# Attention rope products moved one iteration ahead, and the output tail reorganised by row block

A Trainium2 kernel in raw Bass, reviewed for correctness before it was run.

## The reference

~~~python
import math
import jax, jax.numpy as jnp
from jax import lax
import numpy as np
D_MODEL = 2048
BATCH = 1
SEQ = 512
DEPTH = 1
N_META = 16
MIX_WIDTH = D_MODEL
RWKV_WIDTH = MIX_WIDTH // 2
RWKV_HEAD_DIM = 64
RWKV_HEADS = RWKV_WIDTH // RWKV_HEAD_DIM
RWKV_LORA_W = 64
RWKV_LORA_A = 64
RWKV_SHIFT_COLS = 3 * RWKV_WIDTH + RWKV_LORA_W + RWKV_LORA_A
RWKV_COLS = RWKV_SHIFT_COLS + RWKV_WIDTH
DIFF_WIDTH = MIX_WIDTH - RWKV_WIDTH
DIFF_HEAD_DIM = 64
DIFF_V_DIM = 2 * DIFF_HEAD_DIM
DIFF_HEADS = DIFF_WIDTH // DIFF_V_DIM
DIFF_COLS = 4 * DIFF_WIDTH
IN_COLS = RWKV_COLS + DIFF_COLS
ROPE_THETA = 10000.0
Q_BLOCK = 128
NORM_EPS = 1e-6
GN_EPS = 64e-5
SUBLN_EPS = 1e-5
kernel_name = "hymba_rwkv7_diffattn_hybrid"
def rms_norm(x, g, eps=NORM_EPS):
    xf = x.astype(jnp.float32)
    y = xf * lax.rsqrt(jnp.mean(xf * xf, axis=-1, keepdims=True) + eps)
    return (y * g.astype(jnp.float32)).astype(x.dtype)
def rope_tables(L):
    pos = jnp.arange(L, dtype=jnp.float32)
    inv_freq = ROPE_THETA ** (-jnp.arange(0, DIFF_HEAD_DIM, 2, dtype=jnp.float32) / DIFF_HEAD_DIM)
    ang = pos[:, None] * inv_freq[None, :]
    ang = jnp.concatenate([ang, ang], axis=-1)
    return jnp.cos(ang), jnp.sin(ang)
def apply_rope(x, cos, sin):
    half = x.shape[-1] // 2
    x1, x2 = x[..., :half], x[..., half:]
    rot = jnp.concatenate([-x2, x1], axis=-1)
    c = cos[None, :, None, :].astype(x.dtype)
    s = sin[None, :, None, :].astype(x.dtype)
    return x * c + rot * s
def rwkv7_branch(u, mu, w0, w_up, a0, a_up, k_k, k_a, r_k, gn_w, gn_b):
    Bn, L, _ = u.shape
    H, Dh, C = RWKV_HEADS, RWKV_HEAD_DIM, RWKV_WIDTH
    u_prev = jnp.pad(u, ((0, 0), (1, 0), (0, 0)))[:, :-1]
    u = u + (u_prev - u) * mu.astype(u.dtype)
    r = u[..., :C]
    k = u[..., C:2 * C]
    v = u[..., 2 * C:3 * C]
    wd = u[..., 3 * C:3 * C + RWKV_LORA_W]
    ad = u[..., 3 * C + RWKV_LORA_W:]
    w = -jax.nn.softplus(-(w0 + jnp.tanh(wd) @ w_up).astype(jnp.float32)) - 0.5
    decay = jnp.exp(-jnp.exp(w))
    a = jax.nn.sigmoid((a0 + ad @ a_up).astype(jnp.float32))
    hs = lambda t: t.reshape(Bn, L, H, Dh).astype(jnp.float32)
    r, k, v, decay, a = hs(r), hs(k), hs(v), hs(decay), hs(a)
    kk = k * k_k.reshape(H, Dh).astype(jnp.float32)
    kk = kk / jnp.maximum(jnp.sqrt(jnp.sum(kk * kk, axis=-1, keepdims=True)), 1e-12)
    k = k * (1.0 + (a - 1.0) * k_a.reshape(H, Dh).astype(jnp.float32))
    b = kk * a
    def step(S, inp):
        r_t, w_t, k_t, v_t, kk_t, b_t = inp
        sa = jnp.einsum('bhvk,bhk->bhv', S, -kk_t)
        S = S * w_t[:, :, None, :] + sa[..., None] * b_t[:, :, None, :] + v_t[..., None] * k_t[:, :, None, :]
        y = jnp.einsum('bhvk,bhk->bhv', S, r_t)
        return S, y
    tm = lambda t: jnp.moveaxis(t, 1, 0)
    S0 = jnp.zeros((Bn, H, Dh, Dh), jnp.float32)
    _, ys = lax.scan(step, S0, (tm(r), tm(decay), tm(k), tm(v), tm(kk), tm(b)))
    y = jnp.moveaxis(ys, 0, 1)
    mean = jnp.mean(y, axis=-1, keepdims=True)
    var = jnp.mean(jnp.square(y - mean), axis=-1, keepdims=True)
    y = ((y - mean) * lax.rsqrt(var + GN_EPS)).reshape(Bn, L, C)
    y = y * gn_w.astype(jnp.float32) + gn_b.astype(jnp.float32)
    bonus = jnp.sum(r * k * r_k.astype(jnp.float32)[None, None], axis=-1, keepdims=True) * v
    y = y + bonus.reshape(Bn, L, C)
    return y.astype(u.dtype)
def diff_attn_branch(q, k, v, cos, sin, lam_q1, lam_k1, lam_q2, lam_k2, subln_w, lambda_init):
    Bn, L, _ = q.shape
    H, Dh = DIFF_HEADS, DIFF_HEAD_DIM
    q = apply_rope(q.reshape(Bn, L, 2 * H, Dh), cos, sin).reshape(Bn, L, H, 2, Dh)
    k = apply_rope(k.reshape(Bn, L, 2 * H, Dh), cos, sin).reshape(Bn, L, H, 2, Dh)
    v = v.reshape(Bn, L, H, DIFF_V_DIM)
    lam = (jnp.exp(jnp.sum(lam_q1.astype(jnp.float32) * lam_k1.astype(jnp.float32)))
           - jnp.exp(jnp.sum(lam_q2.astype(jnp.float32) * lam_k2.astype(jnp.float32)))
           + lambda_init)
    scale = Dh ** -0.5
    bounds = [0] + list(range(N_META, L, Q_BLOCK)) + [L]
    outs = []
    for s, e in zip(bounds[:-1], bounds[1:]):
        qb = q[:, s:e]
        kb = k[:, :e]
        vb = v[:, :e]
        sc = jnp.einsum('bqhcd,bkhcd->bhcqk', qb, kb).astype(jnp.float32) * scale
        mask = jnp.arange(e)[None, :] <= jnp.arange(s, e)[:, None]
        sc = jnp.where(mask, sc, -jnp.inf)
        p = jax.nn.softmax(sc, axis=-1)
        attn = p[:, :, 0] - lam * p[:, :, 1]
        outs.append(jnp.einsum('bhqk,bkhd->bqhd', attn.astype(vb.dtype), vb))
    o = jnp.concatenate(outs, axis=1)
    o = rms_norm(o, subln_w, SUBLN_EPS) * (1.0 - lambda_init)
    return o.reshape(Bn, L, DIFF_WIDTH)
def setup_inputs(seed: int = 0) -> dict:
    key = jax.random.key(seed)
    ks = jax.random.split(key, 24)
    f32 = jnp.float32
    nrm = lambda k, shape, s: jax.random.normal(k, shape, f32) * s
    H, Dh = RWKV_HEADS, RWKV_HEAD_DIM
    return {
        "x": nrm(ks[0], (BATCH, SEQ, D_MODEL), 1.0),
        "meta_tokens": nrm(ks[1], (N_META, D_MODEL), 1.0),
        "pre_norm_w": 1.0 + nrm(ks[2], (DEPTH, D_MODEL), 0.05),
        "w_in": nrm(ks[3], (DEPTH, D_MODEL, IN_COLS), D_MODEL ** -0.5),
        "rwkv_mu": jax.random.uniform(ks[4], (DEPTH, RWKV_SHIFT_COLS), f32, 0.0, 1.0),
        "rwkv_w0": jax.random.uniform(ks[5], (DEPTH, RWKV_WIDTH), f32, -3.0, 1.0),
        "rwkv_w_up": nrm(ks[6], (DEPTH, RWKV_LORA_W, RWKV_WIDTH), 0.1),
        "rwkv_a0": nrm(ks[7], (DEPTH, RWKV_WIDTH), 0.1),
        "rwkv_a_up": nrm(ks[8], (DEPTH, RWKV_LORA_A, RWKV_WIDTH), 0.1),
        "rwkv_k_k": 0.85 + nrm(ks[9], (DEPTH, RWKV_WIDTH), 0.05),
        "rwkv_k_a": 1.0 + nrm(ks[10], (DEPTH, RWKV_WIDTH), 0.05),
        "rwkv_r_k": nrm(ks[11], (DEPTH, H, Dh), 0.1),
        "rwkv_gn_w": 1.0 + nrm(ks[12], (DEPTH, RWKV_WIDTH), 0.05),
        "rwkv_gn_b": nrm(ks[13], (DEPTH, RWKV_WIDTH), 0.01),
        "diff_lam_q1": nrm(ks[14], (DEPTH, DIFF_HEAD_DIM), 0.1),
        "diff_lam_k1": nrm(ks[15], (DEPTH, DIFF_HEAD_DIM), 0.1),
        "diff_lam_q2": nrm(ks[16], (DEPTH, DIFF_HEAD_DIM), 0.1),
        "diff_lam_k2": nrm(ks[17], (DEPTH, DIFF_HEAD_DIM), 0.1),
        "diff_subln_w": 1.0 + nrm(ks[18], (DEPTH, DIFF_V_DIM), 0.05),
        "w_out": nrm(ks[19], (DEPTH, MIX_WIDTH, D_MODEL), MIX_WIDTH ** -0.5),
        "post_norm_w": 1.0 + nrm(ks[20], (DEPTH, D_MODEL), 0.05),
    }
def reference(x, meta_tokens, pre_norm_w, w_in, rwkv_mu, rwkv_w0, rwkv_w_up, rwkv_a0, rwkv_a_up,
              rwkv_k_k, rwkv_k_a, rwkv_r_k, rwkv_gn_w, rwkv_gn_b, diff_lam_q1, diff_lam_k1,
              diff_lam_q2, diff_lam_k2, diff_subln_w, w_out, post_norm_w):
    Bn = x.shape[0]
    meta = jnp.broadcast_to(meta_tokens[None].astype(x.dtype), (Bn, N_META, D_MODEL))
    h = jnp.concatenate([meta, x], axis=1)
    L = h.shape[1]
    cos, sin = rope_tables(L)
    for layer in range(DEPTH):
        lambda_init = 0.8 - 0.6 * math.exp(-0.3 * layer)
        hn = rms_norm(h, pre_norm_w[layer])
        proj = hn @ w_in[layer]
        u_r = proj[..., :RWKV_SHIFT_COLS]
        g_r = proj[..., RWKV_SHIFT_COLS:RWKV_COLS]
        o = RWKV_COLS
        q_d = proj[..., o:o + DIFF_WIDTH]
        k_d = proj[..., o + DIFF_WIDTH:o + 2 * DIFF_WIDTH]
        v_d = proj[..., o + 2 * DIFF_WIDTH:o + 3 * DIFF_WIDTH]
        g_d = proj[..., o + 3 * DIFF_WIDTH:o + 4 * DIFF_WIDTH]
        y_r = rwkv7_branch(u_r, rwkv_mu[layer], rwkv_w0[layer], rwkv_w_up[layer], rwkv_a0[layer],
                           rwkv_a_up[layer], rwkv_k_k[layer], rwkv_k_a[layer], rwkv_r_k[layer],
                           rwkv_gn_w[layer], rwkv_gn_b[layer]) * jax.nn.silu(g_r)
        y_d = diff_attn_branch(q_d, k_d, v_d, cos, sin, diff_lam_q1[layer], diff_lam_k1[layer],
                               diff_lam_q2[layer], diff_lam_k2[layer], diff_subln_w[layer],
                               lambda_init) * jax.nn.silu(g_d)
        y = jnp.concatenate([y_r, y_d], axis=-1) @ w_out[layer]
        h = h + rms_norm(y, post_norm_w[layer])
    return h[:, N_META:]
_drawn_inputs = setup_inputs
def setup_inputs(seed=0):
    import zlib
    import numpy as np
    out = dict(_drawn_inputs(seed))
    spreads = {}
    factors = {'rwkv_k_k': 200.0,
     'rwkv_gn_b': 35.274,
     'diff_lam_q1': 200.0,
     'diff_subln_w': 9.322,
     'rwkv_a0': 4.271,
     'rwkv_k_a': 3.654,
     'rwkv_gn_w': 3.952,
     'diff_lam_q2': 3.097}
    for name, (base, spread) in spreads.items():
        noise = np.random.default_rng([zlib.crc32(name.encode()), seed]).standard_normal(out[name].shape)
        drawn = base * np.exp(spread * noise) if base else spread * noise
        out[name] = __import__('jax').numpy.asarray(drawn.astype(out[name].dtype))
    for name, factor in factors.items():
        out[name] = (out[name] * factor).astype(out[name].dtype)
    return out
~~~

## The kernel before

This version passed the check below.

Parts that the change does not touch are left out, as marked.

~~~python
import math
import numpy as np
import concourse.bass as bass
from concourse import mybir
from contextlib import ExitStack
F32 = mybir.dt.float32
F32R = mybir.dt.float32r
F16 = mybir.dt.float16
ALU = mybir.AluOpType
ACT = mybir.ActivationFunctionType
AX = mybir.AxisListType.X
P = 128
D = 2048
SEQ = 512
META = 16
L = SEQ + META
KT = D // P
RW = 1024
NP_ = RW // P
HD = 64
CH = 64
PAD = CH - META
TP = PAD + L
NC = TP // CH
TG = 5
TPX = TG * P
GC = 3
NG = NC // GC
UK = 4
UPT = KT // UK
RING = 4
AHEAD = 3
LORA_COL = 3 * RW
G_COL = LORA_COL + P
ATT_COL = G_COL + RW
TILE_COLS = {"rwkv": (RW, 2 * RW, 0, G_COL),
             "attn": (ATT_COL, ATT_COL + RW, ATT_COL + 2 * RW, ATT_COL + 3 * RW)}
FULL = {"rwkv": (True, True, True, False), "attn": (False, True, True, False)}
N_TILES = 1 + 4 * 2 * NP_
EDGE = 248
TURN = 512 - META - 3 * P
EPS, GN_EPS, SUB_EPS = 1e-6, 64e-5, 1e-5
LAM0 = 0.8 - 0.6 * math.exp(0.0)
C_DECAY = math.exp(-0.5)
NEG = -3.0e38
PC = {}
# ... lines 47 to 51 left out
N_PAR = _n
NORM_ORDER = (4, 0, 1, 2, 3)
# ... lines 54 to 79 left out
LEVELS = 6
# ... lines 81 to 87 left out
def hybrid_layer(nc, x, meta_tokens, pre_norm_w, w_in, rwkv_mu, rwkv_w0, rwkv_w_up, rwkv_a0, rwkv_a_up,
# ... lines 89 to 91 left out
    with ctx:
        def sb(name, shape, dt=F32):
            return ctx.enter_context(nc.sbuf_tensor(name, shape, dt))
        def sem(name):
            return ctx.enter_context(nc.semaphore(name))
# ... lines 97 to 121 left out
        ARENA = 16184
# ... lines 123 to 183 left out
        lam_in = carve("start", "lam_in", 4 * HD)
        lam_p = carve("start", "lam_p", HD)
        lam_s = carve("start", "lam_s", 4)
        norm_s = carve("start", "norm_s", 16)
        junk = carve("start", "junk", D)
        junk_d = carve("start", "junk_d", D)
        taken["attn"] = 2 * SEQ + 16
        cos_t = carve("attn", "cos_t", L)
        sin_t = carve("attn", "sin_t", L)
        q_rot = carve("attn", "q_rot", SEQ)
        kr = carve("attn", "kr", L)
        vt = carve("attn", "vt", TG * P)
        rt1 = carve("attn", "rt1", L)
        q_swap = carve("attn", "q_swap", SEQ)
        k_swap = carve("attn", "k_swap", L)
        prob = [carve("attn", f"prob{m}", L) for m in range(2)]
        attn_t = carve("attn", "attn_t", TG * P)
        o_sb = carve("attn", "o_sb", SEQ)
        o_sq = carve("attn", "o_sq", P)
        at_max = carve("attn", "at_max", 2)
        at_neg = carve("attn", "at_neg", 2)
        at_sum = carve("attn", "at_sum", 2)
        at_inv = carve("attn", "at_inv", 2)
        at_var = carve("attn", "at_var", 4)
        at_pow = carve("attn", "at_pow", 4)
        post_b = carve("end", "post_b", D)
        x_again = [carve("end", f"x_again{b}", D) for b in range(4)]
        sq_junk = carve("end", "sq_junk", SEQ)
        sq_sum = carve("end", "sq_sum", 16)
        sq_tot = carve("end", "sq_tot", 8)
        xin = big[:].rearrange("p (t d) -> p t d", t=4)
        ymix = big[:].rearrange("p (k t) -> p k t", k=KT)
        proj_out = xin
        def c32v(name):
            at, w = C32[name]
            return c32[:, at:at + w]
        def c16v(k):
            return c16[:, k * P:(k + 1) * P]
        ident, ident16 = c32v("ident"), c16v(0)
        inside = c16[:, (1 + LEVELS) * P:]
        level_masks = c16[:, P:(1 + LEVELS) * P].rearrange("p (l t) -> p l t", l=LEVELS)
        tiles = [ctx.enter_context(nc.psum_tensor(f"tile{b}", [P, 1024], F32)) for b in range(2)]
        ma = ctx.enter_context(nc.psum_tensor("ma", [P, 1024], F32))
        mb = ctx.enter_context(nc.psum_tensor("mb", [P, 1024], F32))
        S = {}
        def s(name):
            if name not in S:
                S[name] = sem(name)
            return S[name]
        arrived = [sem(f"arrived{b}") for b in range(RING)]
        block = ctx.enter_context(nc.Block())
        INV_AT, INV_SPAN, INV_STEPS = 12.5, 16.8, 15.19
        CHAIN_LAG, CHAIN_SPAN, CHAIN_STEPS = 0.18, 16, 11
        LATE_AT, LATE_SPAN = 4.97, 7.71
        GN_AT = 10.68
        BONUS_AT = 24
        GATE_AT = 24
        STAGE_DVE = (3.8, 5.03, 6, 6.7, 8.0, 8.58)
        LORA_LAG = 4
        LORA_AT = 0.8
        SQ_AT = 60
        LEVEL_1, LEVEL_2 = 1.6, 3.92
        LAST_COLS = (slice(0, SEQ), slice(SEQ, D))
        def inv_at(g, step):
            return INV_AT + INV_SPAN * g + INV_SPAN * step / INV_STEPS
        def chain_at(g, step, late, work="rwkv"):
            if late:
                return (LATE_AT if work == "rwkv" else 0.5) + LATE_SPAN * step / CHAIN_STEPS
            return INV_AT + INV_SPAN * (g + 1) + CHAIN_LAG + CHAIN_SPAN * step / CHAIN_STEPS
        def groups_so_far(i, g, late=0):
            return i * NG + (g + 1 - NG * (1 + late))
        def chunks_so_far(i, ch, late=0):
            return i * NC + (ch + 1 - NC * (1 + late))
        def rwkv_work(i, work, gn, stage, group_norm, inverse, chain):
            gens = []
# ... lines 259 to 270 left out
            return 12 if gn else 0
        def attn_at(gn, qi):
            return 20.5 + 12.2 * qi if gn else 6.5 + 13.0 * qi
        def mixed(i):
            return ymix[:, i, :]
        def column(table, at, i):
            return table[:, at + i:at + i + 1]
        def out_banks(n):
            a, b = (tiles[0], tiles[1]) if n % 2 == 0 else (ma, mb)
            return [a[:, 0:512], a[:, 512:1024], b[:, 0:512], b[:, 512:1024]]
        def squares(act, n):
            for t in range(4):
                if t < 3:
                    act.wait_ge(s("rows_done"), 3 * n + t + 1)
                else:
                    act.wait_ge(s("unit_used"), UPT * N_TILES + KT * (n + 1))
                if n + t:
                    act.wait_ge(s("out_sq"), 4 * n + t)
                nc.scalar.activation(sq_junk, out_banks(n)[t], ACT.Square,
                                     accum_out=sq_sum[:, 4 * t + n:4 * t + n + 1]).then_inc(s("out_sq"), 1)
        def upto(gens, place):
            while True:
                due = [g for g in gens if g[1] is not None and g[1] <= place]
                if not due:
                    return
# ... lines 296 to 301 left out
        class Steps:
            def __init__(self, eng, name):
                self.eng, self.sm, self.n = eng, s(name), 0
            def __call__(self, ins):
                self.n += 1
                ins.then_inc(self.sm, 1)
                self.eng.wait_ge(self.sm, self.n)
            def quiet(self, ins):
                self.n += 1
                ins.then_inc(self.sm, 1)
# ... lines 312 to 316 left out
        ITER = ([("rwkv", None, False), ("rwkv", "rwkv", False)] + [("rwkv", "rwkv", True)] * (NP_ - 2)
# ... lines 318 to 323 left out
        def _(sp):
            xs = x[0].rearrange("(t p) d -> p t d", p=P)
            sp.dma_start(xm[0:META, :], meta_tokens).then_inc(s("meta_in"), 16)
            for t in range(4):
                sp.dma_start(xin[:, t, :], xs[:, t, :]).then_inc(s(f"x_in{t}"), 16)
            sp.dma_start(c32[:], c32_dram).then_inc(s("const_in"), 16)
            sp.dma_start(par_rows[0:25, :], rwkv_mu[0].rearrange("(r c) -> r c", c=P)).then_inc(s("par_in"), 16)
            for name, src in (("w0", rwkv_w0[0]), ("a0", rwkv_a0[0]), ("k_k", rwkv_k_k[0]), ("k_a", rwkv_k_a[0]),
                              ("gn_w", rwkv_gn_w[0]), ("gn_b", rwkv_gn_b[0]),
# ... lines 333 to 335 left out
                sp.dma_start(par_rows[PC[name]:PC[name] + rows, :],
                             src.rearrange("(r c) -> r c", c=P)).then_inc(s("par_in"), 16)
            def load_unit(slot, col, rows0):
                src = w_in[0, rows0:rows0 + UK * P, col].rearrange("(k p) c -> p k c", p=P)
                sp.dma_start(w_raw[:, slot, :].rearrange("p (k c) -> p k c", k=UK),
                             src).then_inc(arrived[slot], 16)
            for h in range(UPT):
                load_unit(h, slice(LORA_COL, LORA_COL + P), h * UK * P)
            sp.dma_start(c16[:], c16_dram).then_inc(s("const16_in"), 16)
            for n, v in enumerate((lam_q1, lam_k1, lam_q2, lam_k2)):
                sp.dma_start(lam_in[:, n * HD:(n + 1) * HD],
                             v[0:1, :].broadcast_to([P, HD])).then_inc(s("lam_in"), 16)
            def body(i, proj, work, gn):
                if proj is None:
                    return
                first = 0 if proj == "rwkv" else NP_
                for k in range(16):
                    if k == 9 and i == 9:
                        sp.wait_ge(s("s_taken"), NP_ * NC)
                        sp.wait_ge(s("y_done"), NP_ * NG)
                        sp.dma_start(cos_t, rope_dram[:, 0:L]).then_inc(s("rope_in"), 16)
                        sp.dma_start(sin_t, rope_dram[:, L:2 * L]).then_inc(s("rope_in"), 16)
                    lora_next = k == 7 and proj == "rwkv"
                    q, h = divmod(k, UPT)
                    at = i * P + (TILE_COLS[proj][q] - first * P)
                    col = slice(at, at + P)
                    sp.wait_ge(s("lo_done"), unit_of(i, k) - (RING - 1))
                    if lora_next and i == 0:
                        sp.wait_ge(s("zeroed"), 1)
                    elif lora_next:
                        sp.wait_ge(s("z_done"), i)
                        sp.wait_ge(s("a_done"), i)
                    load_unit(h, col, h * UK * P)
                    if lora_next:
                        c = slice(i * P, (i + 1) * P)
                        sp.dma_start(wu[0:HD, :], rwkv_w_up[0, :, c]).then_inc(s("lora_w_in"), 16)
                        sp.dma_start(au[HD:P, :], rwkv_a_up[0, :, c]).then_inc(s("lora_w_in"), 16)
            iterations(body)
            def out_units(n, features=range(KT)):
                for k in features:
                    src = w_out[0, k * P:(k + 1) * P, n * SEQ:(n + 1) * SEQ]
                    sp.wait_ge(s("lo_done"), n * KT + (UPT * N_TILES + k - (RING - 1)))
                    sp.dma_start(w_raw[:, k % RING, :], src
                                 ).then_inc(arrived[k % RING], 16)
            out_units(0)
            out_units(1, range(0, RING))
            sp.wait_ge(s("o_made"), NP_)
            sp.dma_start(post_b, post_norm_w[0:1, :].broadcast_to([P, D])).then_inc(s("post_in"), 16)
            out_units(1, range(RING, KT))
            for t in range(4):
                sp.dma_start(x_again[t], xs[:, t, :]).then_inc(s("x_back"), 16)
            for n in range(2, 4):
                out_units(n)
            outs = out[0].rearrange("(t p) d -> p t d", p=P)
            for h, cols in enumerate(LAST_COLS):
                for t in range(4):
                    if t < 3:
                        sp.wait_ge(s("out_made"), 3 * h + t + 1)
                    else:
                        sp.wait_ge(s("out_made_pool"), h + 1)
                    sp.dma_start(outs[:, t, cols], proj_out[:, t, cols]).then_inc(s("out_stored"), 16)
            sp.wait_ge(s("out_stored"), 16 * 8)
        @block.tensor
        def _(pe):
            mm = nc.tensor.matmul
            def feature_tile(o, slot, h, kk_, full, gens=(), place=0):
                kt = h * UK + kk_
                cols = slice(kk_ * P, (kk_ + 1) * P)
                parts = (((EDGE, 0, L // 2), (512, L // 2, L // 2)) if full else ((0, META, SEQ),))
                for part, (w, t) in enumerate(((w_hi, hn_hi), (w_hi, hn_lo), (w_lo, hn_hi))):
                    if part:
                        upto(gens, place - 1 + part / 3)
                    for at, tok, n in parts:
                        last = mm(o[:, at:at + n], w[:, slot, cols], t[:, kt, tok:tok + n],
# ... lines 410 to 418 left out
            for k in range(KT + LORA_LAG):
# ... lines 420 to 429 left out
                if k >= LORA_LAG:
                    h, c = divmod(k - LORA_LAG, UK)
                    pe.wait_ge(s("hn_lo_made"), k - LORA_LAG + 1)
                    pe.wait_ge(s("lo_done"), h + 1)
                    last = feature_tile(tiles[0], h, h, c, True)
                    if c == UK - 1:
                        last.then_inc(s("unit_used"), 1)
            pe.wait_ge(s("const16_in"), 16)
            def gn_pe(i, work):
# ... lines 439 to 443 left out
                pe.wait_ge(s("s_taken"), n * NC)
                mm(mb[:, 0:SEQ], c32v("centre"), ysum, start=True, stop=True).then_inc(s("centre_done"), 1)
                yield gn_at(work) + 4
                pe.wait_ge(s("centre_taken"), n * 2)
# ... lines 448 to 655 left out
            def out_feature(n, k, gens=()):
                banks = out_banks(n)
                pe.wait_ge(s("lo_done"), UPT * N_TILES + n * KT + k + 1)
                if n == 0:
                    pe.wait_ge(s("y_lo"), k + 1)
                for t in range(4):
# ... lines 662 to 667 left out
                    elif k == KT - 1:
                        last.then_inc(s("rows_done"), 1)
                    upto(gens, 4 * k + t)
            def body(i, proj, work, gn):
                gens = rwkv_work(i, work, gn, stage_pe, gn_pe, inv_pe, chain_pe)
                if work == "attn":
                    gens += [attn_stage_pe(i, gn), attn_pe(i, gn)]
                gens = begin(*gens)
                if proj is None:
                    upto(gens, -1)
                    pe.wait_ge(s("tile_freed"), N_TILES)
                    for k in range(KT - 1):
                        out_feature(0, k, gens)
# ... lines 681 to 683 left out
                for k in range(16):
                    q, h = divmod(k, UPT)
                    if proj is not None:
                        u = unit_of(i, k)
                        g = i * 4 + (q + 1)
                        if h == 0 and (i or q):
                            pe.wait_ge(s("tile_freed"), g - 1)
                        pe.wait_ge(s("lo_done"), u + 1)
                    for c in range(UK):
                        if proj is not None:
                            last = feature_tile(tiles[(q + 1) % 2], h, h, c, FULL[proj][q],
                                                gens if work == "rwkv" else (), k * UK + c)
                            if c == UK - 1:
                                last.then_inc(s("unit_used"), 1)
                        upto(gens, k * UK + c)
                upto(gens, 1000)
            iterations(body)
            pe.wait_ge(s("o_made"), NP_)
            for n in range(1, 4):
                if n >= 2:
                    pe.wait_ge(s("out_taken"), 4 * (n - 1))
                for k in range(KT):
                    out_feature(n, k)
        @block.scalar
        def _(act):
            A = nc.scalar.activation
            steps = Steps(act, "act_step")
            def split_hi(u, slot, turn):
                act.wait_ge(arrived[slot], turn * 16)
                if u >= RING:
                    act.wait_ge(s("unit_used"), u - (RING - 1))
                nc.scalar.copy(w_hi[:, slot, :], w_raw[:, slot, :]).then_inc(s("hi_done"), 1)
            for n, t in enumerate((4, 0, 2)):
                act.wait_ge(s(f"x_in{t}" if t < 4 else "meta_in"), 16)
                if n:
                    act.wait_ge(s("norm_sq"), n)
# ... lines 720 to 723 left out
            for k in range(KT):
                act.wait_ge(s("x_turned"), k + 1)
                o = (ma, mb)[k % 2]
                A(hn_hi[:, k, :], o[:, TURN:TURN + L], ACT.Copy,
                  scale=par[:, PC["pre"] + k:PC["pre"] + k + 1]).then_inc(s("hn_hi_made"), 1)
                if k < UPT:
                    split_hi(k, k, 1)
# ... lines 731 to 736 left out
            split_hi(UPT + AHEAD, (UPT + AHEAD) % RING, 2)
            act.wait_ge(s("unit_used"), UPT)
            act.wait_ge(s("zeroed"), 1)
            A(lora[:, PAD:TP], tiles[0][:, EDGE:EDGE + L], ACT.Copy, scale=om_mu[:, 24:25]).then_inc(s("lora_base"), 1)
            act.wait_ge(s("tile_freed"), 1)
            A(lora[0:HD, PAD:TP], lora[0:HD, PAD:TP], ACT.Tanh).then_inc(s("lora_made"), 1)
            def swap_halves(f):
                swap, src, w = ((q_swap, xk, SEQ), (k_swap, xv, L))[f]
                for rows in range(0, P, HD // 2):
                    other = rows ^ (HD // 2)
                    A(swap[rows:rows + HD // 2, 0:w], src[other:other + HD // 2, 0:w],
                      ACT.Copy).then_inc(s("swapped"), 1)
            def tile_act(i, proj, work, gn):
                if proj == "rwkv":
                    for q, (xt, mu) in enumerate(((xk, 8), (xv, 16), (xr, 0))):
# ... lines 752 to 755 left out
                        A(xt[:, PAD:TP], tiles[(q + 1) % 2][:, EDGE:EDGE + L], ACT.Copy,
                          scale=column(om_mu, mu, i)).then_inc(s("x_based"), 1)
                elif work == "attn":
                    for f in range(2):
                        yield 20.8 if gn and f == 0 else 16 * f + 16.3
                        act.wait_ge(s("tile_freed"), i * 4 + (f + 2))
                        act.wait_ge(s("roped"), (i - NP_) * 2 + (f - 1))
                        swap_halves(f)
                yield 63.5
                act.wait_ge(s("unit_used"), i * 16 + 20)
                A(tanh_g[:], tiles[0][:, 0:SEQ], ACT.Tanh, scale=0.5).then_inc(s("gate_tanh"), 1)
            def sq_act(i, work):
                yield SQ_AT
                act.wait_ge(s("tile_freed"), i * 4 + 2)
                if work == "rwkv":
                    act.wait_ge(s("bonus_taken"), i)
# ... lines 772 to 824 left out
            def inv_act(i, g):
                b = g % 2
                n = groups_so_far(i, g)
                W = GC * P
# ... lines 829 to 861 left out
            def attn_act(i, gn):
                n = i - NP_
                at = attn_stage_at(gn)
                if gn:
                    for f in range(2):
                        yield 11.6 + 4 * f
                        act.wait_ge(s("tile_freed"), i * 4 - 1)
                        act.wait_ge(s("arena_freed"), 1)
                        swap_halves(f)
                yield at + 1
                act.wait_ge(s("vt_turned"), n)
                A(vt[:, 0:SEQ], ma[:, 0:SEQ], ACT.Copy).then_inc(s("vt_taken"), 1)
                A(vt[0:META, 512:512 + P], ma[0:META, 512:512 + P], ACT.Copy).then_inc(s("vt_taken"), 1)
                yield 20.9 if gn else at + 1
                if gn:
                    act.wait_ge(s("y_made"), NP_)
                else:
                    act.wait_ge(s("o_made"), n - 1)
                act.wait_ge(s("tile_freed"), i * 4 + 1)
                A(gate2[:], gate[:], ACT.Copy).then_inc(s("gate_moved"), 1)
                for qi in range(4):
                    base = attn_at(gn, qi)
# ... lines 884 to 894 left out
                    steps.quiet(A(attn_t[:, 0:w], ma[:, 0:w], ACT.Copy))
                    A(attn_t[0:META, 512:512 + P], ma[0:META, 512:512 + P], ACT.Copy).then_inc(s("at_taken"), 1)
                    yield base + 11.5
                    act.wait_ge(s("o_taken"), c)
                    A(o_sq, o_sb[:, qi * P:(qi + 1) * P], ACT.Square,
                      accum_out=at_var[:, qi:qi + 1]).then_inc(s("o_squared"), 1)
            def split_y_act():
                act.wait_ge(s("unit_used"), UPT * N_TILES)
                for k in range(KT):
                    yield max(4 * k - 7, -1) if k < KT - 1 else 200
                    act.wait_ge(s("y_made" if k < NP_ else "o_made"), k % NP_ + 1)
                    A(hn_hi[:, k, 0:SEQ], ymix[:, k, :], ACT.Copy).then_inc(s("y_hi"), 1)
            def body(i, proj, work, gn):
                gens = rwkv_work(i, work, gn, stage_act, gn_act, inv_act, chain_act)
                if work == "attn":
# ... lines 910 to 920 left out
                    upto(gens, k * UK + 3)
                upto(gens, 1000)
                steps.clear()
            iterations(body)
            for n in range(1, 4):
                for k in range(KT):
                    u = UPT * N_TILES + n * KT + k + AHEAD
                    if u < UPT * N_TILES + 4 * KT:
                        split_hi(u, u % RING, u // RING + 1)
                    if k == 1:
                        squares(act, n - 1)
            squares(act, 3)
            act.wait_ge(s("out_taken"), 16)
            act.wait_ge(s("tot_powed"), 1)
            for cols in LAST_COLS:
                v = proj_out[:, 3, cols]
                A(v, v, ACT.Copy, scale=sq_tot[:, 7:8]).then_inc(s("out_scaled"), 1)
        @block.gpsimd
        def _(pool):
            T = nc.gpsimd.tensor_tensor
            def split_lo(u, slot):
                pool.wait_ge(s("hi_done"), u + 1)
                T(w_lo[:, slot, :], w_raw[:, slot, :], w_hi[:, slot, :].bitcast(F32),
                  ALU.subtract).then_inc(s("lo_done"), 1)
            nc.gpsimd.memset(power[:], -0.5).then_inc(s("power_made"), 1)
            pool.wait_ge(s("power_made"), 1)
            for n, t in enumerate(NORM_ORDER):
                rows = P if t < 4 else META
                pool.wait_ge(s("norm_var"), n + 1)
                T(norm_s[0:rows, 10 + t:11 + t], norm_s[0:rows, 5 + t:6 + t], power[0:rows, 0:1],
                  ALU.pow).then_inc(s("norm_pow"), 1)
            for u in range(UPT + AHEAD):
                split_lo(u, u % RING)
            def powed(done, out_, in_, w, name, n):
                pool.wait_ge(s(done), n)
                T(out_[:, 0:w], in_[:, 0:w], power[:, 0:w], ALU.pow).then_inc(s(name), 1)
            def stage_pool(i):
# ... lines 958 to 962 left out
            def attn_pool(i, gn):
                yield attn_at(gn, 3) + 12.7
                powed("ovar_taken", at_pow, at_var, 4, "o_powed", i - NP_)
            def body(i, proj, work, gn):
                gens = []
                if work == "rwkv":
                    gens.append(stage_pool(i))
                if gn:
                    gens.append(gn_pool(i, work))
                if work == "attn":
                    gens.append(attn_pool(i, gn))
                gens = begin(*gens)
                for k in range(16):
                    split_lo(unit_of(i, k + AHEAD), (k + AHEAD) % RING)
                    upto(gens, k * UK + 3)
                upto(gens, 1000)
            iterations(body)
            for u in range(UPT * N_TILES + KT + AHEAD, UPT * N_TILES + 4 * KT):
                split_lo(u, u % RING)
            powed("tot_made", sq_tot[:, 4:8], sq_tot[:, 0:4], 4, "tot_powed", 1)
            pool.wait_ge(s("x_back"), 64)
            for h, cols in enumerate(LAST_COLS):
                pool.wait_ge(s("out_scaled"), h + 1)
                T(proj_out[:, 3, cols], proj_out[:, 3, cols], x_again[3][:, cols], ALU.add
                  ).then_inc(s("out_made_pool"), 1)
        @block.vector
        def _(dve):
            V = nc.vector
            steps = Steps(dve, "dve_step")
            TT, STT, TS = V.tensor_tensor, V.scalar_tensor_tensor, V.tensor_scalar
            def token_rows(t):
                return xin[:, t, :] if t < 4 else xm[0:META, :]
            def variance(t):
                rows = P if t < 4 else META
                TS(norm_s[0:rows, 5 + t:6 + t], norm_s[0:rows, t:t + 1], 1.0 / D, EPS, ALU.mult,
                   ALU.add).then_inc(s("norm_var"), 1)
            def squares_here(t):
                dve.wait_ge(s(f"x_in{t}"), 16)
# ... lines 1001 to 1004 left out
            def scaled(n, t):
                rows = P if t < 4 else META
                dve.wait_ge(s("norm_pow"), n + 1)
                v = token_rows(t)
                TS(v, v, norm_s[0:rows, 10 + t:11 + t], None, ALU.mult).then_inc(s("x_scaled"), 1)
            dve.wait_ge(s("norm_sq"), 1)
            variance(4)
# ... lines 1012 to 1036 left out
            for k in range(KT):
                dve.wait_ge(s("hn_hi_made"), k + 1)
                o = (ma, mb)[k % 2]
                STT(hn_lo[:, k, :], o[:, TURN:TURN + L], par[:, PC["pre"] + k:PC["pre"] + k + 1],
                    hn_hi[:, k, :].bitcast(F32), ALU.mult, ALU.subtract).then_inc(s("hn_lo_made"), 1)
            dve.wait_ge(s("const16_in"), 16)
            dve.wait_ge(s("lam_in"), 64)
            for n in range(2):
                steps(TT(lam_p, lam_in[:, 2 * n * HD:(2 * n + 1) * HD], lam_in[:, (2 * n + 1) * HD:(2 * n + 2) * HD],
                         ALU.mult))
                V.reduce_sum(lam_s[:, n:n + 1], lam_p, AX).then_inc(s("lam_dots"), 1)
                dve.wait_ge(s("lam_dots"), n + 1)
            dve.wait_ge(s("lam_exp"), 1)
# ... lines 1050 to 1155 left out
            def inv_dve(i, g):
                b = g % 2
                n = groups_so_far(i, g)
                W = GC * P
# ... lines 1160 to 1164 left out
                dve.wait_ge(s("ab_done"), n)
                TT(b_in[b], ma3, masks, ALU.mult).then_inc(s("ab_taken"), 1)
                dve.wait_ge(s("ab_taken"), n)
                ab32 = ab_in[b]
# ... lines 1169 to 1173 left out
                TT(g3(xt16), g3(xt16), ident16.unsqueeze(1).broadcast_to([P, GC, P]),
                   ALU.add).then_inc(s("first_made"), 1)
                yield inv_at(g, 1.5)
                dve.wait_ge(s("kb_done"), n)
                TT(k_in[b], ma3, masks, ALU.mult).then_inc(s("kb_taken"), 1)
                yield inv_at(g, LEVEL_1)
                level(1, l4[:, 0]).then_inc(s("level_1_made"), 1)
                for l in range(1, LEVELS):
                    yield inv_at(g, 1.7 + 2 * l)
                    dve.wait_ge(s("zz_done"), n * 5 + (l - 5))
                    TT(g3(z16), g3(ma[:, 512:512 + W]), ident16.unsqueeze(1).broadcast_to([P, GC, P]),
                       ALU.add).then_inc(s("zz_taken"), 1)
                    if l == 1:
                        yield inv_at(g, LEVEL_2)
                        for l2 in range(2, LEVELS):
                            level(l2, l4[:, l2 - 1])
                        TT(g3(ab_lo), ab32, g3(ab_hi), ALU.subtract).then_inc(s("levels_made"), 1)
                    yield inv_at(g, 2.7 + 2 * l)
                    dve.wait_ge(s("xt_done"), n * 5 + (l - 5))
# ... lines 1193 to 1197 left out
                dve.wait_ge(s("r_done"), n)
                TT(g3(r16), g3(ma[:, 512:512 + W]), ab32, ALU.add).then_inc(s("r_taken"), 1)
                yield inv_at(g, 14.7)
                dve.wait_ge(s("inv_done"), n)
                V.tensor_copy(t_t[b], ma[:, 0:W]).then_inc(s("inv_taken"), 1)
            def chain_dve(i, g, late, work, gn):
                for c in range(GC):
                    ch = g * GC + c
                    m = chunks_so_far(i, ch, late)
                    yield chain_at(g, 0.8 + 3 * c, late, work)
                    dve.wait_ge(s("g_done"), m)
                    V.tensor_copy(g_sb, mb[:, 0:P]).then_inc(s("g_taken"), 1)
                    yield chain_at(g, 1.8 + 3 * c, late, work)
                    dve.wait_ge(s("u_done"), m)
                    V.tensor_copy(u_sb, mb[:, 0:P]).then_inc(s("u_taken"), 1)
                    yield chain_at(g, 2.8 + 3 * c, late, work)
                    dve.wait_ge(s("s_done"), m)
                    dve.wait_ge(s("s_scaled"), m)
                    STT(state, mb[:, 0:P], w_end[:, ch:ch + 1], state0, ALU.mult, ALU.add).then_inc(s("s_taken"), 1)
            def attn_dve(i, gn):
                n = i - NP_
                at = attn_stage_at(gn)
                yield 9.3 if gn else at - 0.5
                if gn:
                    dve.wait_ge(s("s_taken"), NP_ * NC)
                    dve.wait_ge(s("y_taken"), NP_ * NG)
                    V.memset(at_max, 0.0).then_inc(s("arena_freed"), 1)
                yield 15 if gn else at - 0.3
                if gn:
                    dve.wait_ge(s("arena_freed"), 1)
                    dve.wait_ge(s("rope_in"), 32)
                if not gn:
                    dve.wait_ge(s("roped"), n * 2 - 2)
                dve.wait_ge(s("tile_freed"), i * 4 - 1)
                steps.quiet(TT(rt1[:, 0:SEQ], xk[:, 0:SEQ], cos_t[:, META:L], ALU.mult))
                dve.wait_ge(s("swapped"), n * 8 - 4)
                steps(TT(q_swap, q_swap, sin_t[:, META:L], ALU.mult))
                TT(q_rot, rt1[:, 0:SEQ], q_swap, ALU.add).then_inc(s("roped"), 1)
                yield 19.2 if gn else at + 0.2
                dve.wait_ge(s("roped"), n * 2 - 1)
                steps.quiet(TT(rt1, xv[:, 0:L], cos_t, ALU.mult))
                dve.wait_ge(s("swapped"), n * 8)
                steps(TT(k_swap, k_swap, sin_t, ALU.mult))
                TT(kr, rt1, k_swap, ALU.add).then_inc(s("roped"), 1)
                for qi in range(4):
                    base = attn_at(gn, qi)
                    c = n * 4 + (qi - 3)
                    at = EDGE if qi == 3 else 0
                    width = META + (qi + 1) * P
                    for m, o in ((0, ma), (1, mb)):
                        yield base + 1 + m
                        dve.wait_ge(s("score_done"), c * 2 + (m - 1))
                        d = o[:, at + width - P:at + width]
                        steps(TT(d, d, c32v("causal"), ALU.add))
                        steps(V.reduce_max(at_max[:, m:m + 1], o[:, at:at + width], AX))
                        TS(at_neg[:, m:m + 1], at_max[:, m:m + 1], -HD ** -0.5, None,
# ... lines 1254 to 1266 left out
                dve.wait_ge(s("o_squared"), n * 4)
                TS(at_var, at_var, 1.0 / P, SUB_EPS, ALU.mult, ALU.add).then_inc(s("ovar_taken"), 1)
                yield at + 13
                dve.wait_ge(s("o_powed"), n)
                o3 = o_sb.rearrange("p (m d) -> p m d", m=4)
                TT(o3, o3, at_pow.unsqueeze(2).broadcast_to([P, 4, P]), ALU.mult).then_inc(s("o_scaled"), 1)
                yield at + 14.5
                dve.wait_ge(s("o_turned"), n)
                dve.wait_ge(s("gate_moved"), i)
                STT(mixed(i - 1), gate2[:], gate_sub[:], ma[:, 0:SEQ], ALU.mult, ALU.mult).then_inc(s("o_made"), 1)
            def split_y_dve():
                for k in range(KT):
                    yield max(4 * k - 7, -1) + 0.1 if k < KT - 1 else 200
                    dve.wait_ge(s("y_hi"), k + 1)
                    TT(hn_lo[:, k, 0:SEQ], ymix[:, k, :], hn_hi[:, k, 0:SEQ].bitcast(F32),
                       ALU.subtract).then_inc(s("y_lo"), 1)
            def body(i, proj, work, gn):
                gens = rwkv_work(i, work, gn, stage_dve, gn_dve, inv_dve, chain_dve)
                if work == "attn":
                    gens.append(attn_dve(i, gn))
                gens.append(tile_dve(i, proj, work, gn) if proj is not None else split_y_dve())
                upto(begin(*gens), 1000)
                steps.clear()
            steps.clear()
            iterations(body)
            dve.wait_ge(s("post_in"), 16)
            for n in range(4):
                cols = slice(n * SEQ, (n + 1) * SEQ)
                for t in range(4):
                    dve.wait_ge(s("out_sq"), 4 * n + t + 1)
                    TT(proj_out[:, t, cols], out_banks(n)[t], post_b[:, cols], ALU.mult).then_inc(s("out_taken"), 1)
            steps(V.reduce_sum(sq_tot[:, 0:4], sq_sum.rearrange("p (t n) -> p t n", n=4), AX))
            TS(sq_tot[:, 0:4], sq_tot[:, 0:4], 1.0 / D, EPS, ALU.mult, ALU.add).then_inc(s("tot_made"), 1)
            dve.wait_ge(s("tot_powed"), 1)
            dve.wait_ge(s("out_taken"), 16)
            dve.wait_ge(s("x_back"), 64)
            for cols in LAST_COLS:
                for t in range(3):
                    STT(proj_out[:, t, cols], proj_out[:, t, cols], sq_tot[:, 4 + t:5 + t], x_again[t][:, cols],
                        ALU.mult, ALU.add).then_inc(s("out_made"), 1)
INPUTS = ("x", "meta_tokens", "pre_norm_w", "w_in", "rwkv_mu", "rwkv_w0", "rwkv_w_up", "rwkv_a0", "rwkv_a_up",
          "rwkv_k_k", "rwkv_k_a", "rwkv_r_k", "rwkv_gn_w", "rwkv_gn_b", "diff_lam_q1", "diff_lam_k1",
          "diff_lam_q2", "diff_lam_k2", "diff_subln_w", "w_out", "post_norm_w")
def kernel(**inputs):
    import concourse.bacc as bacc
    from concourse.bass_utils import run_bass_kernel_spmd
    nc = bacc.Bacc("TRN2", target_bir_lowering=False, num_devices=1)
    arrays, args = {}, []
    tables = dict(zip(("table_f32", "table_f16", "table_rope"), constants()))
    for name, a in [(n, inputs[n]) for n in INPUTS] + list(tables.items()):
        a = np.ascontiguousarray(a)
        arrays[name] = a
        args.append(nc.dram_tensor(name, a.shape, mybir.dt.from_np(a.dtype), kind="ExternalInput").ap())
    out = nc.dram_tensor("out", (1, SEQ, D), F32, kind="ExternalOutput").ap()
# ... lines 1321 to 1324 left out
~~~

## The change

The change takes rope multiplications off the start of each attention iteration. Once the next head's q and k tiles have been copied out and swapped, VectorE forms the cosine and sine products in the middle of the current iteration, so only two adds remain at the start of the next one. At the end of the kernel, the last four features of the final output block run row block by row block, so normalisation, residual add and store of block 0 start while TensorE still works on later blocks. Three quarters of each sum of squares is totalled early in `sq_three`, and VectorE now finishes all four row blocks.

~~~diff
--- before.py
+++ after.py
@@ -192,9 +192,9 @@
         sin_t = carve("attn", "sin_t", L)
         q_rot = carve("attn", "q_rot", SEQ)
         kr = carve("attn", "kr", L)
         vt = carve("attn", "vt", TG * P)
-        rt1 = carve("attn", "rt1", L)
+        turned_cos = [carve("attn", f"turned_cos{f}", n) for f, n in enumerate((SEQ, L))]
         q_swap = carve("attn", "q_swap", SEQ)
         k_swap = carve("attn", "k_swap", L)
         prob = [carve("attn", f"prob{m}", L) for m in range(2)]
         attn_t = carve("attn", "attn_t", TG * P)
@@ -210,8 +210,9 @@
         x_again = [carve("end", f"x_again{b}", D) for b in range(4)]
         sq_junk = carve("end", "sq_junk", SEQ)
         sq_sum = carve("end", "sq_sum", 16)
         sq_tot = carve("end", "sq_tot", 8)
+        sq_three = carve("end", "sq_three", 4)
         xin = big[:].rearrange("p (t d) -> p t d", t=4)
         ymix = big[:].rearrange("p (k t) -> p k t", k=KT)
         proj_out = xin
         def c32v(name):
@@ -237,14 +238,15 @@
         LATE_AT, LATE_SPAN = 4.97, 7.71
         GN_AT = 10.68
         BONUS_AT = 24
         GATE_AT = 24
+        ROPE_AT = (26, 39.5)
         STAGE_DVE = (3.8, 5.03, 6, 6.7, 8.0, 8.58)
         LORA_LAG = 4
         LORA_AT = 0.8
         SQ_AT = 60
         LEVEL_1, LEVEL_2 = 1.6, 3.92
-        LAST_COLS = (slice(0, SEQ), slice(SEQ, D))
+        LAST_COLS = [[slice(0, D)]] * 3 + [[slice(0, D // 2), slice(D // 2, D)]]
         def inv_at(g, step):
             return INV_AT + INV_SPAN * g + INV_SPAN * step / INV_STEPS
         def chain_at(g, step, late, work="rwkv"):
             if late:
@@ -279,9 +281,9 @@
             a, b = (tiles[0], tiles[1]) if n % 2 == 0 else (ma, mb)
             return [a[:, 0:512], a[:, 512:1024], b[:, 0:512], b[:, 512:1024]]
         def squares(act, n):
             for t in range(4):
-                if t < 3:
+                if t < 3 or n == 3:
                     act.wait_ge(s("rows_done"), 3 * n + t + 1)
                 else:
                     act.wait_ge(s("unit_used"), UPT * N_TILES + KT * (n + 1))
                 if n + t:
@@ -386,16 +388,15 @@
                 sp.dma_start(x_again[t], xs[:, t, :]).then_inc(s("x_back"), 16)
             for n in range(2, 4):
                 out_units(n)
             outs = out[0].rearrange("(t p) d -> p t d", p=P)
-            for h, cols in enumerate(LAST_COLS):
-                for t in range(4):
-                    if t < 3:
-                        sp.wait_ge(s("out_made"), 3 * h + t + 1)
-                    else:
-                        sp.wait_ge(s("out_made_pool"), h + 1)
+            made = 0
+            for t in range(4):
+                for cols in LAST_COLS[t]:
+                    made += 1
+                    sp.wait_ge(s("out_made"), made)
                     sp.dma_start(outs[:, t, cols], proj_out[:, t, cols]).then_inc(s("out_stored"), 16)
-            sp.wait_ge(s("out_stored"), 16 * 8)
+            sp.wait_ge(s("out_stored"), 16 * made)
         @block.tensor
         def _(pe):
             mm = nc.tensor.matmul
             def feature_tile(o, slot, h, kk_, full, gens=(), place=0):
@@ -701,10 +702,20 @@
             pe.wait_ge(s("o_made"), NP_)
             for n in range(1, 4):
                 if n >= 2:
                     pe.wait_ge(s("out_taken"), 4 * (n - 1))
-                for k in range(KT):
+                for k in range(KT if n < 3 else KT - RING):
                     out_feature(n, k)
+            banks = out_banks(3)
+            for t in range(4):
+                y = slice(t * P, (t + 1) * P)
+                for k in range(KT - RING, KT):
+                    if t == 0:
+                        pe.wait_ge(s("lo_done"), UPT * N_TILES + 3 * KT + k + 1)
+                    mm(banks[t], hn_hi[:, k, y], w_hi[:, k % RING, :], start=False, stop=False)
+                    mm(banks[t], hn_hi[:, k, y], w_lo[:, k % RING, :], start=False, stop=False)
+                    last = mm(banks[t], hn_lo[:, k, y], w_hi[:, k % RING, :], start=False, stop=(k == KT - 1))
+                last.then_inc(s("rows_done"), 1)
         @block.scalar
         def _(act):
             A = nc.scalar.activation
             steps = Steps(act, "act_step")
@@ -929,13 +940,8 @@
                         split_hi(u, u % RING, u // RING + 1)
                     if k == 1:
                         squares(act, n - 1)
             squares(act, 3)
-            act.wait_ge(s("out_taken"), 16)
-            act.wait_ge(s("tot_powed"), 1)
-            for cols in LAST_COLS:
-                v = proj_out[:, 3, cols]
-                A(v, v, ACT.Copy, scale=sq_tot[:, 7:8]).then_inc(s("out_scaled"), 1)
         @block.gpsimd
         def _(pool):
             T = nc.gpsimd.tensor_tensor
             def split_lo(u, slot):
@@ -978,14 +984,10 @@
                 upto(gens, 1000)
             iterations(body)
             for u in range(UPT * N_TILES + KT + AHEAD, UPT * N_TILES + 4 * KT):
                 split_lo(u, u % RING)
-            powed("tot_made", sq_tot[:, 4:8], sq_tot[:, 0:4], 4, "tot_powed", 1)
-            pool.wait_ge(s("x_back"), 64)
-            for h, cols in enumerate(LAST_COLS):
-                pool.wait_ge(s("out_scaled"), h + 1)
-                T(proj_out[:, 3, cols], proj_out[:, 3, cols], x_again[3][:, cols], ALU.add
-                  ).then_inc(s("out_made_pool"), 1)
+            for t in range(4):
+                powed("tot_made", sq_tot[:, 4 + t:5 + t], sq_tot[:, t:t + 1], 1, "tot_powed", t + 1)
         @block.vector
         def _(dve):
             V = nc.vector
             steps = Steps(dve, "dve_step")
@@ -1213,8 +1215,21 @@
                     yield chain_at(g, 2.8 + 3 * c, late, work)
                     dve.wait_ge(s("s_done"), m)
                     dve.wait_ge(s("s_scaled"), m)
                     STT(state, mb[:, 0:P], w_end[:, ch:ch + 1], state0, ALU.mult, ALU.add).then_inc(s("s_taken"), 1)
+            def rope_parts(f, n):
+                src, swap, table = ((xk, q_swap, slice(META, L)), (xv, k_swap, slice(0, L)))[f]
+                w = table.stop - table.start
+                dve.wait_ge(s("tile_freed"), (n + NP_) * 4 + f - 2)
+                if n > 1:
+                    dve.wait_ge(s("roped"), n * 2 + f - 3)
+                steps.quiet(TT(turned_cos[f], src[:, 0:w], cos_t[:, table], ALU.mult))
+                dve.wait_ge(s("swapped"), n * 8 + 4 * f - 4)
+                steps(TT(swap, swap, sin_t[:, table], ALU.mult))
+            def next_rope(i):
+                for f in range(2):
+                    yield ROPE_AT[f]
+                    rope_parts(f, i + 1 - NP_)
             def attn_dve(i, gn):
                 n = i - NP_
                 at = attn_stage_at(gn)
                 yield 9.3 if gn else at - 0.5
@@ -1225,21 +1240,14 @@
                 yield 15 if gn else at - 0.3
                 if gn:
                     dve.wait_ge(s("arena_freed"), 1)
                     dve.wait_ge(s("rope_in"), 32)
-                if not gn:
-                    dve.wait_ge(s("roped"), n * 2 - 2)
-                dve.wait_ge(s("tile_freed"), i * 4 - 1)
-                steps.quiet(TT(rt1[:, 0:SEQ], xk[:, 0:SEQ], cos_t[:, META:L], ALU.mult))
-                dve.wait_ge(s("swapped"), n * 8 - 4)
-                steps(TT(q_swap, q_swap, sin_t[:, META:L], ALU.mult))
-                TT(q_rot, rt1[:, 0:SEQ], q_swap, ALU.add).then_inc(s("roped"), 1)
-                yield 19.2 if gn else at + 0.2
-                dve.wait_ge(s("roped"), n * 2 - 1)
-                steps.quiet(TT(rt1, xv[:, 0:L], cos_t, ALU.mult))
-                dve.wait_ge(s("swapped"), n * 8)
-                steps(TT(k_swap, k_swap, sin_t, ALU.mult))
-                TT(kr, rt1, k_swap, ALU.add).then_inc(s("roped"), 1)
+                    rope_parts(0, n)
+                TT(q_rot, turned_cos[0], q_swap, ALU.add).then_inc(s("roped"), 1)
+                yield 19.2 if gn else at - 0.2
+                if gn:
+                    rope_parts(1, n)
+                TT(kr, turned_cos[1], k_swap, ALU.add).then_inc(s("roped"), 1)
                 for qi in range(4):
                     base = attn_at(gn, qi)
                     c = n * 4 + (qi - 3)
                     at = EDGE if qi == 3 else 0
@@ -1283,28 +1291,48 @@
             def body(i, proj, work, gn):
                 gens = rwkv_work(i, work, gn, stage_dve, gn_dve, inv_dve, chain_dve)
                 if work == "attn":
                     gens.append(attn_dve(i, gn))
+                    if proj is not None:
+                        gens.append(next_rope(i))
                 gens.append(tile_dve(i, proj, work, gn) if proj is not None else split_y_dve())
                 upto(begin(*gens), 1000)
                 steps.clear()
             steps.clear()
             iterations(body)
             dve.wait_ge(s("post_in"), 16)
-            for n in range(4):
+            def taken_out(n, t):
                 cols = slice(n * SEQ, (n + 1) * SEQ)
-                for t in range(4):
-                    dve.wait_ge(s("out_sq"), 4 * n + t + 1)
-                    TT(proj_out[:, t, cols], out_banks(n)[t], post_b[:, cols], ALU.mult).then_inc(s("out_taken"), 1)
-            steps(V.reduce_sum(sq_tot[:, 0:4], sq_sum.rearrange("p (t n) -> p t n", n=4), AX))
-            TS(sq_tot[:, 0:4], sq_tot[:, 0:4], 1.0 / D, EPS, ALU.mult, ALU.add).then_inc(s("tot_made"), 1)
-            dve.wait_ge(s("tot_powed"), 1)
-            dve.wait_ge(s("out_taken"), 16)
-            dve.wait_ge(s("x_back"), 64)
-            for cols in LAST_COLS:
-                for t in range(3):
+                dve.wait_ge(s("out_sq"), 4 * n + t + 1)
+                TT(proj_out[:, t, cols], out_banks(n)[t], post_b[:, cols], ALU.mult).then_inc(s("out_taken"), 1)
+            def total(t):
+                dve.wait_ge(s("out_sq"), 12 + t + 1)
+                TS(sq_tot[:, t:t + 1], sq_sum[:, 4 * t + 3:4 * t + 4], 1.0 / D, sq_three[:, t:t + 1], ALU.mult,
+                   ALU.add).then_inc(s("tot_made"), 1)
+            def rows_out(t):
+                dve.wait_ge(s("tot_powed"), t + 1)
+                dve.wait_ge(s("out_taken"), 12 + t + 1)
+                for cols in LAST_COLS[t]:
                     STT(proj_out[:, t, cols], proj_out[:, t, cols], sq_tot[:, 4 + t:5 + t], x_again[t][:, cols],
                         ALU.mult, ALU.add).then_inc(s("out_made"), 1)
+            for n in range(3):
+                for t in range(4):
+                    taken_out(n, t)
+            steps(V.reduce_sum(sq_three, sq_sum.rearrange("p (t n) -> p t n", n=4)[:, :, 0:3], AX))
+            steps(TS(sq_three, sq_three, 1.0 / D, EPS, ALU.mult, ALU.add))
+            dve.wait_ge(s("x_back"), 64)
+            total(0)
+            taken_out(3, 0)
+            rows_out(0)
+            total(1)
+            taken_out(3, 1)
+            total(2)
+            rows_out(1)
+            taken_out(3, 2)
+            total(3)
+            rows_out(2)
+            taken_out(3, 3)
+            rows_out(3)
 INPUTS = ("x", "meta_tokens", "pre_norm_w", "w_in", "rwkv_mu", "rwkv_w0", "rwkv_w_up", "rwkv_a0", "rwkv_a_up",
           "rwkv_k_k", "rwkv_k_a", "rwkv_r_k", "rwkv_gn_w", "rwkv_gn_b", "diff_lam_q1", "diff_lam_k1",
           "diff_lam_q2", "diff_lam_k2", "diff_subln_w", "w_out", "post_norm_w")
 def kernel(**inputs):
~~~

## The check

The check is the build for the chip, then a run in the instruction-level simulator with its race detector on. The run must end, and the outputs must be finite and agree with the reference within bounds. The ways it can end:

A. it passes
B. a data race: two accesses to the same memory (SBUF, PSUM or DRAM) that nothing orders, a PSUM bank conflict among them
C. a semaphore race: a wait that different increments can meet, or an increment or clear that is not ordered with a wait and can change what the wait sees
D. deadlock or hang: instructions wait on each other for ever, whether the build finds the cycle, the simulator stops, or the run times out
E. NaN or inf turns up in an output or on the way
F. wrong values: finite, but they differ from the reference by more than the check allows
G. a read of memory that was never written or still holds another tile's data, or an access out of bounds
H. the build refuses the kernel: no space, an operand or instruction that the hardware rules do not allow, or a check of the builder such as low-precision accumulation
I. the chip stops the program with an error

## The review, before the run

**Rope semaphores.** Iteration i=9 has n=1 and i=16 has n=8.
- The q and k tiles for work i come from iteration i-1, so they are freed at `tile_freed` 4i-2 and 4i-1. `(n + NP_) * 4 + f - 2` gives exactly these.
- `swapped` rises by four per `swap_halves`. For n=1 the waits are 4 and 8, met by `attn_act` in i=9. For n=2 they are 12 and 16, met by `tile_act` in the same iteration. The formula `n * 8 + 4 * f - 4` matches.
- Overwriting `turned_cos[f]` needs the previous add finished. That add raises `roped` to 2(n-1)+f-1 = 2n+f-3, which is the wait.
- ScalarE still waits for `roped` before it rewrites `q_swap` or `k_swap`.

Inside `rope_parts` the final `steps(...)` waits on a count that includes the quiet cosine product, so both add operands are complete in the next iteration. i=9 makes its own parts because i=8 has rwkv work. i=16 has no projection, so it makes none ahead and uses those from i=15.

**Old values of `q_rot` and `kr`.** VectorE has passed all eight `score_done` waits of the previous head before either add, so TensorE has finished reading them.

**Deadlock by place.** VectorE runs its generators by place. At 26 it needs the ScalarE swap at 16.3 (20.8 in i=9). At 39.5 it needs the swap at 32.3. Those swaps wait on tile copies and `roped` adds that should sit earlier; `tile_dve` is not shown, but the ScalarE places imply it.

**Arena.** The attention carve starts at 1040 and now ends at 8208, against 16184. It grows by 512, and `at_max` moves to 8192. Its memset still follows `s_taken` and `y_taken`; other attention writers follow `arena_freed` or the equivalent rope DMA waits. The end group gains four columns. Its loads follow `o_made`, after all rope reads.

**Last TensorE block.**
- `out_feature(3, k)` covers k=0..11, bringing `unit_used` to 260+48+12 = 320.
- The last `split_hi`, u=323, waits for 323-3 = 320, so it is released.
- Units 320..323 occupy slots 0..3, and each is awaited through `lo_done` in the t=0 pass. No later unit overwrites them.
- Each `banks[t]` is a full 2 KiB bank. Continuing with `start=False` keeps the sum, consistent with the accumulation rules on the Trainium skill's PSUM page.
- `rows_done` is 9 after n=0..2, then 10..13. `squares(act, 3)` waits for `3 * n + t + 1`, also 10..13. ScalarE reads bank t while TensorE writes only later banks.
- `out_taken` 8 still guards the reuse of `ma` and `mb`.

**Tail counts.**
- `out_taken` is 12 after three blocks. `rows_out(t)` waits for 13+t, after the matching `taken_out(3, t)` has been issued.
- `tot_made` and `tot_powed` both go 1..4 in t order.
- `out_made` goes 1, 2, 3, then 4 and 5. The store loop waits in that order and ends at 16*5.
- `x_back` reaches 64 before the first residual add.

**Uninitialised reads and numerics.** `sq_three` reduces columns n=0..2 after `out_sq` 12, so all twelve are written. `total(t)` reads column 4t+3 after `out_sq` 13+t. The result is sum/D + EPS, with EPS added once. `TS` mixes an immediate with a [P, 1] fp32 pointer scalar; the Trainium skill's page on DVE scalar operands describes both kinds.

**Least trust.** The strided read `[:, :, 0:3]` of `sq_sum` is unordered with ScalarE writing column 4t+3 of that same tensor. The bytes are disjoint, so only a detector using bounding ranges would object. Second is the hidden rwkv arena layout near 8192.

Chances: A 83%, B 6%, C 1%, D 4%, E 1%, F 2%, G 1%, H 2%, I 0%.

Forecast: A.

## The result

The version passed the check. It also gave the right result on a Trainium2 chip.

## An earlier try

An earlier version of this change deadlocked:

~~~text
DeadlockException: Deadlock detected!
simulate(): machine quiescent with 21 timeline(s) still parked — deadlock:
  core 0 I-12883: parked on DeviceAcquire { device: Engine { engine: Activation, component: WAIT_STAGE }, role: OTHER, parts: DeviceParts { mask: 65535, mode: 0 } }
  core 0 I-12883: parked on SemWait { wait: SyncWait { sync_type: semaphore, id: 194, ant_name: Some("o_taken"), wait_mode: sem_ge_imm, wait_value: Some(2), wait_reg: None }, receive_overhead_ns: 8 }
  core 0 I-12885: parked on DeviceAcquire { device: Engine { engine: Activation, component: WAIT_STAGE }, role: OTHER, parts: DeviceParts { mask: 65535, mode: 0 } }
  core 0 I-14234: parked on SemWait { wait: SyncWait { sync_type: semaphore, id: 204, ant_name: Some("hi_done"), wait_mode: sem_ge_imm, wait_value: Some(164), wait_reg: None }, receive_overhead_ns: 35 }
  core 0 I-14236: parked on DeviceAcquire { device: Engine { engine: Pool, component: WAIT_STAGE }, role: OTHER, parts: DeviceParts { mask: 65535, mode: 0 } }
  core 0 I-14238: parked on DeviceAcquire { device: Engine { engine: Pool, component: WAIT_STAGE }, role: OTHER, parts: DeviceParts { mask: 65535, mode: 0 } }
[cut]
~~~

From that version to this one:

~~~diff
--- before.py
+++ after.py
@@ -1214,19 +1214,20 @@
                     V.tensor_copy(u_sb, mb[:, 0:P]).then_inc(s("u_taken"), 1)
                     yield chain_at(g, 2.8 + 3 * c, late, work)
                     dve.wait_ge(s("s_done"), m)
                     dve.wait_ge(s("s_scaled"), m)
                     STT(state, mb[:, 0:P], w_end[:, ch:ch + 1], state0, ALU.mult, ALU.add).then_inc(s("s_taken"), 1)
             def rope_parts(f, n):
                 src, swap, table = ((xk, q_swap, slice(META, L)), (xv, k_swap, slice(0, L)))[f]
                 w = table.stop - table.start
                 dve.wait_ge(s("tile_freed"), (n + NP_) * 4 + f - 2)
-                dve.wait_ge(s("roped"), n * 2 + f - 2)
+                if n > 1:
+                    dve.wait_ge(s("roped"), n * 2 + f - 3)
                 steps.quiet(TT(turned_cos[f], src[:, 0:w], cos_t[:, table], ALU.mult))
                 dve.wait_ge(s("swapped"), n * 8 + 4 * f - 4)
                 steps(TT(swap, swap, sin_t[:, table], ALU.mult))
             def next_rope(i):
                 for f in range(2):
                     yield ROPE_AT[f]
                     rope_parts(f, i + 1 - NP_)
             def attn_dve(i, gn):
                 n = i - NP_
~~~

## Which parts matter

Each of these was run through the same check:

- the change without its part at lines 705 to 937 (from `for k in range(KT):`) of the kernel before: was refused by the build ("ValueError: Slice must be None, int, slice, DynSlice, or RuntimeValue /   line 1344, in kernel: hybrid_layer(nc, *args, out) /   line 708, in hybrid_layer: @block.scalar")

## Why

**Rope, the place that an earlier try decides.** `rope_parts(f, n)` overwrites `turned_cos[f]`, which head n-1's add has read. The adds run q, k, q, k, so head n-1's add for f raises `roped` to 2(n-1)+f-1 = 2n+f-3. The code waits for exactly that: `dve.wait_ge(s("roped"), n * 2 + f - 3)`, skipped at n=1, where there is no earlier head.

The earlier try differed only here. It waited for `n * 2 + f - 2`, one more. In iteration 9, `next_rope` calls the helper with n=2.
- For f=0 it asked for 2. Head 1's `kr` add, at place 19.2, had made that count before place 26.
- For f=1 it asked for 3. The third increment is head 2's `q_rot` add in iteration 10.

The waiter stands at place 39.5 of iteration 9, and `upto(begin(*gens), 1000)` finishes that iteration before the next one starts. The holder therefore comes later on VectorE's own queue, and VectorE waits for itself.

The log fits. ScalarE is parked on `o_taken` 2, which is qi=1 of head 1 at place 20.5+12.2+11.5 = 44.2, after 39.5. Pool's `hi_done` 164 is then a consequence. VectorE's own parked line is not among those printed, and the increment of `o_taken` is left out. The one-hunk difference between the versions is what pins the cause.

With the corrected count, iteration 9 asks for 1 and 2, both already made. Iteration 15 prepares n=8, asks for 13 and 14, and has reached 14 by its second add at place -0.2.

**Swaps.** The waits `n * 8 + 4 * f - 4` are 12 and 16 for n=2. ScalarE makes eight increments for head 1 and four each at 20.8 and 32.3, before VectorE's 26 and 39.5. Each swap in `tile_act` waits for the add that last read its buffer, through `(i - NP_) * 2 + (f - 1)`. The following `steps(...)` waits on a count that includes the quiet cosine product, so both operands of the next add are complete.

**TensorE's last block.** Features 0 to 11 take `unit_used` to 260+48+12 = 320, by the count that the printed waits imply. The last `split_hi`, unit 323, asks for 320. The four tail features fill four distinct ring slots, and the t=0 pass waits for each through `lo_done`. A tail of five features would ask five units of a ring of four and leave `unit_used` at 319, so unit 323 would never be split (not run).

`rows_done` goes from 9 to 10..13, which `if t < 3 or n == 3` and `3 * n + t + 1` ask for. Banks are whole, so ScalarE's read of bank t meets TensorE only on later banks.

**Totals and stores.** The reduction into `sq_three` follows `out_sq` 12. It skips column 4t+3, which ScalarE may be writing, and the race detector accepted that. `total(t)` waits for `out_sq` 13+t. `out_made` counts 1, 2, 3, then 4 and 5, in the order in which the store loop asks.

**The left-out part.** Without the part at lines 705 to 937 the build stops inside the scalar block. The old `for cols in LAST_COLS` then indexes with a list, since `LAST_COLS` is now a list per row block. This shows only that the new table and the removal of ScalarE's old tail belong together. It says nothing about the row order on TensorE.

**Not settled.** The evidence does not show whether each tail wait is needed or by what margin. The bodies of `out_feature` and `tile_dve` are partly or wholly left out.

## On a chip

The version gave the right result on a Trainium2 chip, so nothing that the simulator left open showed in that run. A clean run does not prove every order that timing allows: the PSUM page of the Trainium skill says that two engines on one bank and quadrant at the same time raise an error or return wrong data, and in the last output block the code's use of separate banks together with the `rows_done` and `out_sq` waits keeps the engines apart.

## The review in hindsight

The forecast was right. The deciding step was "That add raises `roped` to 2(n-1)+f-1 = 2n+f-3, which is the wait." The earlier try, one higher at that very line, deadlocked.

The review used the equation only to show that the overwrite is safe. It did not place the add before the waiter on VectorE's queue, which is what keeps the wait from hanging. Its deadlock paragraph followed the swaps and tile copies, named the `roped` adds only as something that the swaps wait on and that "should sit earlier", and did not take up VectorE's waits on itself. The printed places close that: the adds stand at 15 and 19.2 in iteration 9 and at -0.3 and -0.2 later, before 26 and 39.5.

The TensorE count of 320 against unit 323 was worked out in full. The strided read of `sq_sum`, named as the place of least trust, was accepted by the detector.

## What to carry to other kernels

When work for the next trip moves into the current one, recompute each wait threshold from the increment that ends the access it protects, and check that this increment, where the same engine makes it, is issued before the wait at the new place. A wait whose missing increment comes only from the same engine, later in its own order, never ends, and the engines reported as parked may only be its followers. Try the first trip that runs ahead, with real numbers, for each part of the helper: here f=0 passed at the wrong threshold and f=1 did not. When a shared table changes shape, check every loop that indexes with it.
